# A change to a kernel

A Trainium2 kernel in raw Bass. Each change is traced through the code before it is run; then its result is given, and at the end why.

## The inputs

From the reference program:

~~~python
D_MODEL = 2048
BATCH = 1
SEQ = 128
DEPTH = 1
DEC_BATCH = 1
DEC_SEQ = 512
PAST_LEN = 128
GRID_W = 64
DN_HEADS = 8
DN_DK = 128
DN_DV = 128
DN_CONV = 5
ML_HEADS = 4
ML_DK = 128
ML_DV = 256
CHUNK = 64
N_EXPERTS = 16
EC_CAPACITY = 2
D_EXPERT = 1024
N_MOD = 6
EPS = 1e-6
DN_QK = DN_HEADS * DN_DK
DN_V = DN_HEADS * DN_DV
ML_QK = ML_HEADS * ML_DK
ML_V = ML_HEADS * ML_DV
DN_CONV_CH = 2 * DN_QK + DN_V
IN_SIZES = (DN_QK, DN_QK, DN_V, DN_V, 2 * DN_HEADS, 2 * DN_HEADS,
            ML_QK, ML_QK, ML_V, ML_V, 2 * ML_HEADS, 2 * ML_HEADS,
            D_MODEL, D_MODEL)
D_IN = sum(IN_SIZES)
kernel_name = 'hybrid_deltanet_mlstm_ec_diffusion_step'
_drawn_inputs = setup_inputs
def setup_inputs(seed: int = 0) -> dict:
    key = jax.random.key(seed)
    ks = iter(jax.random.split(key, 40))
    f32 = jnp.float32
    D = D_MODEL
    def nrm(shape, scale):
        return jax.random.normal(next(ks), shape, f32) * scale
    def gain(shape):
        return 1.0 + nrm(shape, 0.02)
    dt = jnp.exp(jax.random.uniform(next(ks), (DEPTH, 2, DN_HEADS), f32, -6.9, -2.3))
    a_init = jax.random.uniform(next(ks), (DEPTH, 2, DN_HEADS), f32, 1.0, 16.0)
    f_bias = jax.random.uniform(next(ks), (DEPTH, 2, ML_HEADS), f32, 3.0, 6.0)
    return {
        'x_prompt': nrm((BATCH, SEQ, D), 1.0),
        'x_sample': nrm((DEC_BATCH, DEC_SEQ, D), 1.0),
        'state_dn': nrm((DEC_BATCH, DEPTH, 2, DN_HEADS, DN_DK, DN_DV), 0.1),
        'state_ml_c': nrm((DEC_BATCH, DEPTH, 2, ML_HEADS, ML_DK, ML_DV), 0.1),
        'state_ml_n': nrm((DEC_BATCH, DEPTH, 2, ML_HEADS, ML_DK), 0.1),
        'state_ml_m': nrm((DEC_BATCH, DEPTH, 2, ML_HEADS), 0.5),
        'c': nrm((DEC_BATCH, D), 1.0),
        'c_ctx': nrm((D,), 1.0),
        'w_mod': nrm((DEPTH, D, N_MOD * D), 0.5 * D ** -0.5),
        'b_mod': nrm((DEPTH, N_MOD * D), 0.02),
        'pre1_gain': gain((DEPTH, D)),
        'w_in': nrm((DEPTH, D, D_IN), D ** -0.5),
        'b_in': nrm((DEPTH, D_IN), 0.02),
        'dn_conv_w': nrm((DEPTH, DN_CONV, DN_CONV_CH), DN_CONV ** -0.5),
        'dn_a_log': jnp.log(a_init),
        'dn_dt_bias': dt + jnp.log(-jnp.expm1(-dt)),
        'dn_onorm': gain((DEPTH, DN_DV)),
        'ml_i_bias': nrm((DEPTH, 2, ML_HEADS), 0.1),
        'ml_f_bias': f_bias,
        'ml_onorm': gain((DEPTH, ML_HEADS, ML_DV)),
        'w_up_a': nrm((DEPTH, DN_V, D), DN_V ** -0.5),
        'w_up_b': nrm((DEPTH, ML_V, D), ML_V ** -0.5),
        'w_out': nrm((DEPTH, D, D), D ** -0.5),
        'post1_gain': gain((DEPTH, D)),
        'pre2_gain': gain((DEPTH, D)),
        'w_router': nrm((DEPTH, D, N_EXPERTS), D ** -0.5),
        'w_gate': nrm((DEPTH, N_EXPERTS, D, D_EXPERT), D ** -0.5),
        'w_up': nrm((DEPTH, N_EXPERTS, D, D_EXPERT), D ** -0.5),
        'w_down': nrm((DEPTH, N_EXPERTS, D_EXPERT, D), D_EXPERT ** -0.5),
        'post2_gain': gain((DEPTH, D)),
    }
def setup_inputs(seed=0):
    import zlib
    import numpy as np
    out = dict(_drawn_inputs(seed))
    spreads = {}
    factors = {'state_ml_c': 2.963,
     'state_ml_n': 4.22,
     'state_ml_m': 2.889,
     'ml_onorm': 4.866,
     'post1_gain': 3.479,
     'post2_gain': 8.0}
    for name, (base, spread) in spreads.items():
        noise = np.random.default_rng([zlib.crc32(name.encode()), seed]).standard_normal(out[name].shape)
        drawn = base * np.exp(spread * noise) if base else spread * noise
        out[name] = jnp.asarray(drawn.astype(out[name].dtype))
    for name, factor in factors.items():
        out[name] = (out[name] * factor).astype(out[name].dtype)
    return out
~~~

## The kernel

This version passes the check below. Parts that the changes do not touch are left out, as marked.

~~~python
from contextlib import ExitStack
import numpy as np
import concourse.bass as bass
from concourse import mybir
ALU = mybir.AluOpType
ACT = mybir.ActivationFunctionType
F32 = mybir.dt.float32
F32R = mybir.dt.float32r
BF16 = mybir.dt.bfloat16
U32 = mybir.dt.uint32
AX = mybir.AxisListType
P = 128
D = 2048
# ... lines 14 to 30 left out
N_TILES = 88
# ... lines 32 to 55 left out
class Bank:
# ... lines 57 to 59 left out
        self.before = {name: n for n, name in enumerate(names)}
    def wait_free(self, eng, step, fill):
        wait(eng, self.emptied, self.before[step, fill])
    def wait_filled(self, eng, step, fill):
        wait(eng, self.filled, self.before[step, fill] + 1)
    def wait_emptied(self, eng, step, fill):
        wait(eng, self.emptied, self.before[step, fill] + 1)
class Chip:
    def __init__(self, sem, ins, outs, scratch):
        self.sem = sem
# ... lines 70 to 76 left out
        self.d_proj, self.d_x1, self.d_h2, self.d_y, self.d_rows = (
            scratch[n] for n in ("d_proj", "d_x1", "d_h2", "d_y", "d_rows"))
# ... lines 79 to 94 left out
MOD_GROUPS = 6
N_MOD_LOADS = MOD_GROUPS * KT
HALF_T, HALF_K = T // 2, KT // 2
N_CLASSIC = 29
PAIR_TILE = 28
N_PAIRS = (N_TILES - PAIR_TILE) // 2
EARLY_MODS = 2 * KT + 8
B11, T3, T1, T2, B21, T4, B22 = range(7)
MOD_AFTER = (B11, T2)
# ... lines 104 to 124 left out
def part_number(p, j):
    return 7 * p + j
def phase_front(nc, k):
# ... lines 128 to 131 left out
    with ExitStack() as mem:
        def sb(name, shape, dt=F32):
            return mem.enter_context(nc.sbuf_tensor(name, shape, dt))
        rows = sb("mod_rows", [P, 512])
        ssq, root, rstd = (sb(n, [P, TT]) for n in ("x_ssq", "x_root", "x_rstd"))
        bias_step = sb("bias_step", [P, N_PAIRS])
# ... lines 138 to 147 left out
        PARTS = ("x0", "x1", "x2", "x3", "b21", "b12", "b11")
# ... lines 149 to 152 left out
        mod_slot, = overlay(mem, [("mod_slot", [P, D], F32)])
# ... lines 154 to 159 left out
        w_hi, w_lo = (w_hi0, w_hi1), (w_lo0, w_lo1)
        a_hi, a_lo = ([[h[:, r, HALF_K * c:HALF_K * (c + 1), :] for c in range(2)] for r in range(2)]
                      for h in (k.h_hi, k.h_lo))
        s4_hi, s4_lo = a_hi[1][0], a_lo[1][0]
        s4_sum = k.h_lo_sum[:, 1, 0:HALF_K, :]
        left = {B11: (a_hi[0][0], a_lo[0][0]), T3: (s3_hi[:], s3_lo[:]), T1: (s1_hi[:], s1_lo[:]),
                T2: (s2_hi[:], s2_lo[:]), B21: (a_hi[0][1], a_lo[0][1]), T4: (a_hi[1][1], a_lo[1][1]),
                B22: (s4_hi, s4_lo)}
        place_of = {B22: 0, T1: 1, T2: 2, T4: 3}
        def part_place(p, j):
            return {B21: 4, T3: 5, B11: 6}[j] if j in (B21, T3, B11) else (place_of[j] + p) % 4
        def part(p, j):
            return sums[part_place(p, j)]
# ... lines 173 to 178 stand in the diff
        CUT = CHUNKS[0][1] - NP_TOK
        taken = [0]
        def carve(width):
            a = taken[0]
            taken[0] += width
            return x_tok[:].rearrange("p t n -> p (t n)")[:, a:a + width]
        raw = [carve(RAW) for b in range(2)]
        cv = carve(CV)
        sl = [carve(T) for b in range(2)]
        sq, rt = carve(T), carve(T)
        gm = carve(T)[0:48]
        cond = k.cond
        s = {n: k.sem(n) for n in ("chan_in", "const_in", "rowp_in", "cond_ready", "rows_zeroed", "x_rooted", "x_normed",
                                   "x_turned", "mod_used", "mod_copied", "mod_turned", "mod_stored", "a1_ready",
                                   "h_affine", "h_high", "h_low", "win_high", "win_low", "proj_summed", "evac", "conv",
                                   "silu", "sq", "ones", "root", "normed", "gates_read", "gates_turned", "raw_zeroed",
                                   "vec_ready", "vec_turned", "vec_copied", "gates_copied", "s_sum", "s_high", "s_low",
# ... lines 196 to 201 stand in the diff
        stored = k.proj_stored = [k.sem(f"proj_stored{b}") for b in range(2)]
        bank = [[k.bank[2 * b], k.bank[2 * b + 1]] for b in range(2)]
        x_sample, x_prompt = k.bank[4:6], k.bank[6:8]
        bank_a, bank_c, bank_d, bank_b = k.bank[2], k.bank[3], k.bank[0], k.bank[1]
        part_bank = {B11: bank_a, T3: bank_c, T1: bank_d, T2: bank_b, B21: bank_a, T4: bank_c, B22: bank_d}
        def mod_sum(g):
            return k.bank[3 * g] if g < 2 else k.bank[7 - 2 * (g % 2)]
        def mod_turn(g):
            return k.bank[2] if g < 2 else k.bank[6]
        def wait_landed(eng, place):
            eng.wait_ge(landed[place % FRONT_SLOTS], 16 * (place // FRONT_SLOTS + 1))
        GROUP_END = {(KT * (g + 1) - EARLY_MODS - 1) // len(MOD_AFTER): g for g in range(2, MOD_GROUPS)}
        def columns_of(rows_ap, r0, r1):
# ... lines 215 to 217 left out
        with nc.Block() as block:
            @block.sync
            def _(sp):
                sp.dma_start(k.chan[:], k.d_chan).then_inc(s["chan_in"], 16)
                sp.dma_start(k.const[:], k.d_const).then_inc(s["const_in"], 16)
                for place, (kind, n) in enumerate(FRONT_LOADS):
                    slot = place % FRONT_SLOTS
                    if place >= FRONT_SLOTS:
                        old, m = FRONT_LOADS[place - FRONT_SLOTS]
                        sp.wait_ge(s["mod_used" if old == "mod" else "win_low"], m + 1)
                    if kind == "mod":
                        sp.dma_start(ring[slot][:], k.d_wmod[n]).then_inc(landed[slot], 16)
                    else:
                        sp.dma_start(ring[slot][:], k.d_win[tile_of(n)].rearrange("p k n -> p (k n)")
                                     ).then_inc(landed[slot], 16)
# ... lines 233 to 236 left out
                def load_mod(c):
                    if EARLY_MODS + c < N_MOD_LOADS:
                        sp.wait_ge(s["mod_used"], EARLY_MODS + c)
                        sp.dma_start(mod_slot[:], k.d_wmod[EARLY_MODS + c]).then_inc(s["slot_in"], 16)
                sp.wait_ge(s["win_low"], N_CLASSIC - 2)
                load_part(0, T3, "b12_in")
                sp.wait_ge(s["win_low"], N_CLASSIC - 1)
                load_part(0, B11, "b11_in")
                sp.wait_ge(s["win_low"], N_CLASSIC)
                load_part(0, B22, "b22_in")
                sp.wait_ge(s["s_low"], 3)
                load_part(0, B21, "b21_in")
                sp.wait_ge(s["proj_summed"], N_CLASSIC)
                load_mod(0)
                for p in range(N_PAIRS):
                    for j, sem in ((B11, "b11_in"), (T3, "b12_in"), (T1, "b22_in"), (T2, None), (B21, "b21_in")):
                        if p + 1 < N_PAIRS and sem:
                            sp.wait_ge(s["part_summed"], part_number(p, j) + 1)
# ... lines 255 to 260 stand in the diff
                for b in range(2):
                    sp.wait_ge(s["out_made"], MADE * N_PAIRS - 1 + b)
                    sp.dma_start(k.d_proj[N_TILES - 2 + b], ob[b][:]).then_inc(k.last_stored, 16)
            @block.gpsimd
            def _(pool):
                pool.memset(rows[:], 0.0)
                pool.drain().then_inc(s["rows_zeroed"], 1)
                for kk in range(KT):
                    pool.wait_ge(s["h_affine"], kk + 1)
                    pool.tensor_copy(k.h_hi[:, :, kk, :], h32[kk % 2][:].rearrange("p (r t) -> p r t", r=2)
                                     ).then_inc(s["h_high"], 1)
                for n in range(N_TILES - 2):
                    p = (n - PAIR_TILE) // 2
# ... lines 274 to 288 left out
                    pool.dma_start(k.d_proj[n], ob[n % 2][:]).then_inc(stored[n % 2], 16)
                for b in range(2):
                    pool.wait_ge(stored[b], 16 * (N_TILES // 2 - 1))
            @block.tensor
            def _(pe):
                pe.sem_inc(s["ones"], 1)
                def mod_products(q, tile):
# ... lines 296 to 301 left out
                    mm.then_inc(s["mod_used"], 1)
# ... lines 303 to 306 left out
                def late_mod_chunk(c):
                    if EARLY_MODS + c < N_MOD_LOADS:
                        pe.wait_ge(s["slot_in"], 16 * (c + 1))
                        mod_products(EARLY_MODS + c, mod_slot)
# ... lines 311 to 352 left out
                def part_products(p, j):
                    m = part_number(p, j)
# ... lines 355 to 363 left out
                    mm.then_inc(s["part_summed"], 1)
# ... lines 365 to 403 left out
                for p in range(N_PAIRS):
# ... lines 405 to 408 left out
                    part_products(p, B11)
# ... lines 410 to 440 left out
            def wait_store(eng, n):
                wait(eng, stored[n % 2], 16 * (n // 2))
            @block.scalar
            def _(act):
# ... lines 445 to 459 left out
                def copy_mod(g):
                    act.wait_ge(s["mod_used"], KT * (g + 1))
# ... lines 462 to 491 left out
                def roots(n):
                    act.wait_ge(s["ones"], n + 2)
                    act.wait_ge(s["normed"], n + 1)
                    sc, bi = k.chan[:, V_L2S + n:V_L2S + n + 1], k.chan[:, V_L2B + n:V_L2B + n + 1]
                    act.activation(rt[:, 0:NP_TOK], k.bank[5][:, 0:P], ACT.Sqrt, bias=bi, scale=sc)
                    act.activation(rt[:, NP_TOK:T], k.bank[4][:], ACT.Sqrt, bias=bi, scale=sc
# ... lines 498 to 545 left out
                def part_high(p, j):
                    m = part_number(p, j)
                    if m >= HI_SLOTS:
                        act.wait_ge(s["part_summed"], m - HI_SLOTS + 1)
                    if j in (B11, B21, B22):
                        act.wait_ge(s[{B11: "b11_in", B21: "b21_in", B22: "b22_in"}[j]], 16 * (p + 1))
# ... lines 552 to 570 left out
                for p in range(N_PAIRS):
                    na = PAIR_TILE + 2 * p
                    act.wait_ge(s["part_summed"], part_number(p, B11) + 1)
# ... lines 574 to 585 left out
                    for j in range(7):
                        m = part_number(p, j) + HI_SLOTS
                        if m < 7 * N_PAIRS:
# ... lines 589 to 594 left out
                        if j == B11 and p - 1 in GROUP_END:
# ... lines 596 to 598 left out
            def _(dve):
# ... lines 600 to 608 left out
                def store_mod(g):
                    dve.wait_ge(s["mod_turned"], g + 1)
                    src = mod_turn(g)[:].rearrange("p (u j c) -> p u j c", u=4, j=4)
                    for part_ in (0, 1) if g < 2 else (g,):
                        j0, jn, m0 = (2 * part_, 2, part_ * KT + 8 * g) if g < 2 else (0, 4, part_ * KT)
                        add = dve.tensor_tensor(
                            k.modT[:, m0:m0 + 4 * jn, :].rearrange("p (j u) c -> p u j c", j=jn),
                            src[:, :, j0:j0 + jn, 0:2],
                            k.chan[:, V_BMOD + m0:V_BMOD + m0 + 4 * jn].rearrange("p (j u) -> p u j", j=jn).unsqueeze(3)
# ... lines 618 to 695 left out
                def t_sum(p, j):
                    out = part(p, j)[:]
                    if j == T1:
                        dve.wait_ge(s["b12_in"], 16 * (p + 1))
                        dve.wait_ge(s["b11_in"], 16 * (p + 1))
                        combine(out, b12[:], b11[:], ALU.subtract).then_inc(s["t_sum"], 1)
# ... lines 702 to 709 left out
                def split_low(m):
                    if m < 7 * N_PAIRS:
# ... lines 712 to 728 left out
                dve.wait_ge(s["mod_used"], EARLY_MODS)
# ... lines 730 to 749 left out
                for p in range(N_PAIRS):
# ... lines 751 to 753 left out
                    nxt = p + 1 < N_PAIRS
                    split_low(part_number(p, B11) + HI_SLOTS)
                    if p == 0:
                        combine(s4_sum, full(a_hi[0][1]), full(s2_hi[:]), ALU.subtract)
                    split_low(part_number(p, T3) + HI_SLOTS)
# ... lines 759 to 761 left out
                    split_low(part_number(p, T1) + HI_SLOTS)
                    dve.wait_ge(s["part_summed"], part_number(p, T2) + 1)
# ... lines 764 to 781 left out
                    split_low(part_number(p, T2) + HI_SLOTS)
# ... lines 783 to 791 left out
                    dve.wait_ge(s["part_summed"], part_number(p, B21) + 1)
# ... lines 793 to 802 left out
                    split_low(part_number(p, B21) + HI_SLOTS)
                    dve.wait_ge(s["part_summed"], part_number(p, T4) + 1)
                    dve.tensor_tensor(c21, shaped(bank_c[:, 0:HALF_T]), c21, ALU.add).then_inc(s["out_made"], 1)
                    if nxt:
                        t_sum(p + 1, T2)
                    split_low(part_number(p, T4) + HI_SLOTS)
                    dve.wait_ge(s["part_summed"], part_number(p, B22) + 1)
# ... lines 810 to 818 left out
                    split_low(part_number(p, B22) + HI_SLOTS)
# ... lines 820 to 823 left out
A_FILLS = [["kT", "G", "KK", *first] + [f"{x}{s}" for s in LEVELS[1:]] + ["XTend", "KS", "P", "O"]
           for x, first in (("Y", ["XY1"]), ("XT", []))]
FIRST_STEP, LAST_STEP = 0, TT - 1
DN_LEFT_OUT = {FIRST_STEP: ("QS", "KS"), LAST_STEP: ("kT", "S")}
B_FILLS = [["vT", "QK"] + [f"XY{s}" for s in LEVELS[1:]] + ["QS", "S"], ["vT", "QK", "QS", "S"]]
def columns(ap, s, other, heads=P):
    if s == P // 2:
        return bass.AP(ap.tensor, ap.offset + (s if other else 0), [list(ap.ap[0]), [heads, 4], [1, s]])
    pair = [s, 2] if other else [3 * s, 2]
    return bass.AP(ap.tensor, ap.offset + (s if other else 0),
                   [list(ap.ap[0]), [heads, 4], [4 * s, P // (4 * s)], pair, [1, s]])
def phase_deltanet(nc, k):
    with ExitStack() as mem:
        def sb(name, shape):
# ... lines 838 to 845 stand in the diff
        Y = [sb(f"Y{p}", [P, 4, P]) for p in range(2)]
        strip = [[sb(f"LT_level{s}_{p}", [P, 4, P]) for s in LEVELS] for p in range(2)]
# ... lines 848 to 855 stand in the diff
        QUADS = [(q, q % 2, 4 * (q // 2)) for q in range(4)]
        x24, e24, l24, gg = (mem.enter_context(nc.sbuf_tensor(n, [P, TT, 24], F32)) for n in (
            "gate_x", "gate_e", "gate_l", "gate_gg"))
        al = sb("gate_al", [P, 16])
        bf, ba, bp = (k.sem(n) for n in ("gates_by_vector", "gates_by_scalar", "gates_by_tensor"))
# ... lines 861 to 866 stand in the diff
            lower_upper = bass.AP(both.tensor, both.offset, [list(both.ap[0]), [P, 4], [2 * s, P // (2 * s)],
                                                             [4 * P + s, 2], [1, s]])
            cells = dict(b=P // (2 * s), two=2)
            mask = k.level(n).rearrange("p (b two s) -> p b two s", **cells).unsqueeze(1)
            return eng.tensor_tensor(strip[p][n][:].rearrange("p h (b two s) -> p h b two s", **cells), lower_upper,
                                     mask.to_broadcast([P, 4, P // (2 * s), 2, s]), ALU.mult)
        def steps(eng, body):
            for step in range(TT):
                body(step, (step, (TT - step) % TT), min(step, 1))
        with nc.Block() as block:
# ... lines 877 to 886 stand in the diff
                fetch(1, (1, TT - 1), 1, 0, 16, landed)
                B[2].wait_filled(sp, 0, "vT")
                B[3].wait_filled(sp, 0, "vT")
                fetch(1, (1, TT - 1), 0, 16, 24, v_landed)
                for d in range(2):
                    sp.wait_ge(used[d], 2)
                fetch(1, (1, TT - 1), 0, 0, 16, landed)
                sp.dma_start(k.ml_first[:], k.d_proj.rearrange("m p t -> p m t")[:, T_MLQ:T_MLQ + 16, 0:P]
                             ).then_inc(k.ml_first_in, 16)
                for step in range(2, TT):
                    for m0, m1, arrived in ((16, 24, v_landed), (0, 16, landed)):
                        for d in range(2):
                            if m0:
                                B[2 + d].wait_filled(sp, step - 1, "vT")
                            else:
                                sp.wait_ge(used[d], step * 2)
                            fetch(step, (step, TT - step), d, m0, m1, arrived)
                sp.wait_ge(k.rows_out, 16)
                sp.wait_ge(k.last_stored, 32)
                sp.wait_ge(prompt_done, 4)
                for q, d, h0 in QUADS:
                    sp.dma_start(k.o_sdn[d, h0:h0 + 4].rearrange("h p n -> p h n"), S[0][q][:]
# ... lines 909 to 911 left out
            def _(pool):
                pool.memset(k.o_dn[:], 0.0)
                for q in range(4):
                    pool.memset(S[0][q][:], 0.0)
# ... lines 916 to 925 left out
            def _(pe):
                def fill(bank, step, name, args, width=P):
                    bank.wait_free(pe, step, name)
                    for h in range(4):
                        terms = args(h)
                        for n, (lhs, rhs) in enumerate(terms):
                            mm = pe.matmul(bank.t[:, h * width:(h + 1) * width], lhs, rhs, start=(n == 0),
                                           stop=(n == len(terms) - 1))
                    mm.then_inc(bank.filled, 1)
                def turn(bank, step, name, src):
                    bank.wait_free(pe, step, name)
                    for h in range(4):
                        mm = pe.transpose(bank.t[:, h * P:(h + 1) * P], src(h), k.ident)
                    mm.then_inc(bank.filled, 1)
                def body(step, tiles, x):
                    read = (staged[0], staged[0]) if step == FIRST_STEP else staged
                    for q, d, h0 in QUADS:
                        arrivals = (landed[0], v_landed[0], 16) if step == FIRST_STEP else (
# ... lines 944 to 963 stand in the diff
                    for n, s in enumerate(LEVELS[1:], 1):
                        c = (n + 1) % 2
                        for p in range(2):
                            pe.wait_ge(even_ready[p], step * 7 + n)
                            if n > 1:
                                pe.wait_ge(carried[p], step * 6 + (n - 1))
                            pe.wait_ge(strips[p], step * 6 + n)
                            fill(A[2 * p], step, f"Y{s}", lambda h: [(strip[p][n][:, h, :], E[p][c][:, h, :])])
                            (A if n == 1 else B)[2 * p].wait_emptied(pe, step, f"XY{s // 2}")
                            turn(A[2 * p + 1], step, f"XT{s}", lambda h: O[p][c][:, h, :])
                        for p in range(2):
                            A[2 * p].wait_emptied(pe, step, f"Y{s}")
                            A[2 * p + 1].wait_emptied(pe, step, f"XT{s}")
                            fill(B[2 * p], step, f"XY{s}", lambda h: [(XT[2 * p][:, h, :], Y[p][:, h, :])])
                    for q, d, h0 in QUADS:
                        p = q // 2
                        pe.wait_ge(even_ready[p], step * 7 + 7) if d == 0 else B[2 * p].wait_emptied(pe, step, "XY64")
                        pe.wait_ge(carried[p], step * 6 + 6)
                        turn(A[q], step, "XTend", lambda h: (E, O)[d][p][0][:, h, :])
# ... lines 983 to 990 stand in the diff
                        else:
                            B[q].wait_filled(pe, step, "QK")
                            B[q].wait_emptied(pe, step, "vT")
                        pe.sem_inc(used[d], 1)
                        right = R if step > FIRST_STEP else vtok
                        fill(A[q], step, "P", lambda h: [(XT[q][:, h, :], right[q][:, h, :])])
                    for q, d, h0 in QUADS:
                        fill(A[q], step, "O", lambda h: [(sc[q][:, h, :], vn[q][:, h, :])])
                        if step < LAST_STEP:
                            fill(B[q], step, "S", lambda h: [(ktok[q][:, h, :], vs[q][:, h, :])])
                pe.wait_ge(bf, 2)
                for d, lhs in enumerate((k.tri[0], k.tri[1], k.ones)):
                    mm = pe.matmul(gate_bank[:, d * TT * 24:(d + 1) * TT * 24], lhs,
# ... lines 1004 to 1007 left out
            def _(act):
# ... lines 1009 to 1020 left out
                def body(step, tiles, x):
                    for q, d, h0 in QUADS:
                        if step < LAST_STEP:
                            A[q].wait_filled(act, step, "kT")
                            act.activation(ktok[q][:], h4(A[q].t[:]), ACT.Copy).then_inc(A[q].emptied, 1)
                        B[q].wait_filled(act, step, "vT")
                        act.activation(vtok[q][:], h4(B[q].t[:]), ACT.Copy).then_inc(B[q].emptied, 1)
                    for q, d, h0 in QUADS:
                        A[q].wait_filled(act, step, "G")
                        for h in range(4):
                            c = d * 8 + h0 + h
                            ex = act.activation(DT[q][:, h, :], A[q].t[:, h * P:(h + 1) * P], ACT.Exp,
# ... lines 1033 to 1045 left out
                    for q, d, h0 in QUADS:
                        A[q].wait_filled(act, step, "XTend")
                        act.activation(XT[q][:], h4(A[q].t[:]), ACT.Copy).then_inc(A[q].emptied, 1)
                    for q, d, h0 in QUADS:
                        A[q].wait_filled(act, step, "P")
                        for h in range(4):
                            c = d * 8 + h0 + h
# ... lines 1053 to 1060 left out
            def _(dve):
# ... lines 1062 to 1093 left out
                dve.tensor_tensor(k.bw[:], k.beta[:], k.wS[:], ALU.mult)
                dve.drain()
                dve.wait_ge(zeroed, 1)
                def carry(p, n):
                    s, b = LEVELS[n], n % 2
                    old, heads = (k.ident, 0) if n == 0 else (O[p][1 - b][:], P)
                    dve.tensor_copy(columns(E[p][b][:], s, True), columns(old, s, True, heads))
                    dve.tensor_copy(columns(O[p][b][:], s, False), columns(old, s, False, heads))
                def body(step, tiles, x):
                    if x == 1:
                        dve.wait_ge(state_in, 64)
                    for q, d, h0 in QUADS:
                        if d == 0:
                            B[q].wait_filled(dve, step, "vT")
                            carry(q // 2, 0)
                    for q, d, h0 in QUADS:
                        A[q].wait_filled(dve, step, "KK")
                        A[q].wait_emptied(dve, step, "G")
                        for h in range(4):
                            c = d * 8 + h0 + h
                            op = dve.scalar_tensor_tensor(
                                out=NT[q // 2][:, 1 - d, h, :], in0=A[q].t[:, h * P:(h + 1) * P],
                                scalar=col(k.beta[:], tiles[d], c, c + 1), in1=DT[q][:, h, :],
                                op0=ALU.mult, op1=ALU.mult)
                        op.then_inc(A[q].emptied, 1)
                        if d == 1:
                            dve.drain()
                            cut(dve, q // 2, 0).then_inc(first_strip[q // 2], 1)
                    for n, s in enumerate(LEVELS):
                        b = n % 2
                        for p in range(2):
                            bank = (A if n == 0 else B)[2 * p]
# ... lines 1126 to 1134 left out
                        if n == 0:
                            for q, d, h0 in QUADS:
                                B[q].wait_filled(dve, step, "QK")
                                dve.tensor_tensor(sc[q][:], h4(B[q].t[:]), DT[q][:], ALU.mult).then_inc(B[q].emptied, 1)
                    if step > FIRST_STEP:
                        for q, d, h0 in QUADS:
                            B[q].wait_filled(dve, step, "QS")
                            for h in range(4):
                                c = d * 8 + h0 + h
                                o = col(k.o_dn[:], tiles[d], (h0 + h) * P, (h0 + h + 1) * P)
                                op = dve.scalar_tensor_tensor(out=o, in0=B[q].t[:, h * P:(h + 1) * P],
                                                              scalar=col(k.eG[:], tiles[d], c, c + 1), in1=o,
                                                              op0=ALU.mult, op1=ALU.add)
                            op.then_inc(B[q].emptied, 1)
                            A[q].wait_filled(dve, step, "KS")
                            B[q].wait_emptied(dve, step, "vT")
                            for h in range(4):
                                c = d * 8 + h0 + h
                                op = dve.scalar_tensor_tensor(out=R[q][:, h, :], in0=A[q].t[:, h * P:(h + 1) * P],
                                                              scalar=col(k.neg_eG[:], tiles[d], c, c + 1),
                                                              in1=vtok[q][:, h, :], op0=ALU.mult, op1=ALU.add)
                            op.then_inc(A[q].emptied, 1)
                    dve.drain()
                    for q, d, h0 in QUADS:
# ... lines 1159 to 1161 left out
                        o = col(k.o_dn[:], tiles[d], h0 * P, (h0 + 4) * P)
                        dve.tensor_tensor(o, o, A[q].t[:], ALU.add).then_inc(A[q].emptied, 1)
                        if step < LAST_STEP:
                            B[q].wait_filled(dve, step, "S")
                            for h in range(4):
                                c = d * 8 + h0 + h
                                op = dve.scalar_tensor_tensor(out=S[x][q][:, h, :], in0=S[x][q][:, h, :],
                                                              scalar=col(k.eT[:], tiles[d], c, c + 1),
                                                              in1=B[q].t[:, h * P:(h + 1) * P], op0=ALU.mult,
                                                              op1=ALU.add)
                            op.then_inc(B[q].emptied, 1)
# ... lines 1173 to 1176 left out
M_FILLS = {"A": ["kT", "QK", "NP1", "NP3"], "B": ["v01", "NQ0", "NQ2", "S0", "S2"],
           "C": ["v23", "NQ1", "NQ3", "S1", "S3"], "D": ["Cbc", "Mbc", "NP0", "NP2"]}
ML_LEFT_OUT = {FIRST_STEP: [f"NQ{h}" for h in range(4)], LAST_STEP: ["kT"] + [f"S{h}" for h in range(4)]}
def phase_mlstm(nc, k):
    DA = DV_ML + 1
    with ExitStack() as mem:
        def sb(name, shape):
            return mem.enter_context(nc.sbuf_tensor(name, shape, F32))
# ... lines 1185 to 1187 left out
        ktok, ET, PT, kw = (dirs(n, [P, 4, P]) for n in ("ml_ktok", "expT", "pT", "kweighted"))
        vtok = dirs("ml_vtok", [P, 4, DA])
        nu = [dirs(f"numerator{b}_", [P, 4, DA]) for b in range(2)]
        S = [dirs(f"C{'ps'[x]}", [P, 4, DA]) for x in range(2)]
# ... lines 1192 to 1214 left out
        with nc.Block() as block:
            @block.sync
            def _(sp):
                def fetch(d, step):
                    tile = step if d == 0 or step == 0 else TT - step
                    sp.dma_start(staged2[step % 2][d][:], k.d_proj.rearrange("m p t -> p m t")[
                        :, T_MLQ:T_MLQ + 16, tile * P:(tile + 1) * P]).then_inc(landed2[step % 2][d], 16)
                for d in range(2):
                    fetch(d, 1)
                for d in range(2):
                    sp.dma_start(S[1][d][:, :, 0:DV_ML], k.d_smc[d].rearrange("h p n -> p h n")).then_inc(state_in, 16)
                    for h in range(4):
                        sp.dma_start(S[1][d][:, h, DV_ML:DA], k.d_smn[d, h:h + 1, :].rearrange("a p -> p a")
                                     ).then_inc(state_in, 16)
                for d in range(2):
                    fetch(d, 2)
                for g, t0 in ((k.z_gate, T_Z), (k.mo_gate, T_MO)):
                    sp.dma_start(g[:], k.d_proj[t0:t0 + 8].rearrange("m p t -> p m t")).then_inc(gates_in, 16)
                for step in range(3, TT):
                    for d in range(2):
                        bank[d]["A"].wait_filled(sp, step - 2, "NP3")
                        fetch(d, step)
                sp.wait_ge(gates_in, 32)
                sp.wait_ge(prompt_done, 1)
                for d in range(2):
                    sp.dma_start(k.o_smc[d].rearrange("h p n -> p h n"), S[0][d][:, :, 0:DV_ML]).then_inc(state_out, 16)
                    for h in range(4):
                        sp.dma_start(k.o_smn[d, h:h + 1, :].rearrange("a p -> p a"), S[0][d][:, h, DV_ML:DA]
# ... lines 1243 to 1246 left out
            def _(pool):
                for d in range(2):
                    pool.memset(vtok[d][:, :, DV_ML:DA], 1.0)
                    pool.memset(S[0][d][:], 0.0)
# ... lines 1251 to 1253 left out
            def _(pe):
                def body(step, tiles, x, buf, loads):
                    staged = staged2[buf] if step > FIRST_STEP else (k.ml_first, k.ml_first)
                    def carried_over(d, h):
                        b, fq = bank[d], "BC"[h % 2]
                        b[fq].wait_free(pe, step, f"NQ{h}")
                        pe.matmul(b[fq].t[:, 0:DA], staged[d][:, h, :], S[x][d][:, h, :], start=True,
                                  stop=True).then_inc(b[fq].filled, 1)
                    def within(d, h):
                        b, fp = bank[d], "DA"[h % 2]
                        b["A"].wait_emptied(pe, step, "QK")
                        b[fp].wait_free(pe, step, f"NP{h}")
                        pe.matmul(b[fp].t[:, 0:DA], PT[d][:, h, :], vtok[d][:, h, :], start=True, stop=True
# ... lines 1267 to 1272 left out
                    for d in range(2):
                        b = bank[d]
                        if step == FIRST_STEP:
# ... lines 1276 to 1278 left out
                        if step < LAST_STEP:
                            b["A"].wait_free(pe, step, "kT")
                            for h in range(4):
                                mm = pe.transpose(b["A"].t[:, h * P:(h + 1) * P], staged[d][:, 4 + h, :], k.ident)
                            mm.then_inc(b["A"].filled, 1)
                        for n, f in enumerate("BC"):
                            b[f].wait_free(pe, step, ("v01", "v23")[n])
                            for j in range(4):
                                mm = pe.transpose(b[f].t[:, j * P:(j + 1) * P], staged[d][:, 8 + 4 * n + j, :], k.ident)
                            mm.then_inc(b[f].filled, 1)
                    for d in range(2):
# ... lines 1290 to 1293 left out
                        b["A"].wait_free(pe, step, "QK")
                        for h in range(4):
                            mm = pe.matmul(b["A"].t[:, h * P:(h + 1) * P], staged[d][:, 4 + h, :], staged[d][:, h, :],
                                           start=True, stop=True)
                        mm.then_inc(b["A"].filled, 1)
                    if step > FIRST_STEP:
# ... lines 1300 to 1304 left out
                    else:
                        pe.wait_ge(zeroed, 1)
                        for d in range(2):
                            bank[d]["B"].wait_emptied(pe, step, "v01")
                            bank[d]["C"].wait_emptied(pe, step, "v23")
                    for h in range(4):
                        for d in range(2):
                            within(d, h)
                            if h < 2 and step > FIRST_STEP:
                                carried_over(d, h + 2)
                    for h in range(4 if step < LAST_STEP else 0):
                        for d in range(2):
# ... lines 1317 to 1319 left out
                            b[f].wait_free(pe, step, f"S{h}")
                            pe.matmul(b[f].t[:, 0:DA], kw[d][:, h, :], vtok[d][:, h, :], start=True, stop=True
# ... lines 1322 to 1324 left out
            def _(act):
# ... lines 1326 to 1333 left out
                def body(step, tiles, x, buf, loads):
                    for d in range(2):
                        b = bank[d]
                        if step < LAST_STEP:
                            b["A"].wait_filled(act, step, "kT")
                            wait(act, s[d]["kw"], step)
                            act.activation(ktok[d][:], h4(b["A"].t[:]), ACT.Copy).then_inc(b["A"].emptied, 1)
                        for n, f in enumerate("BC"):
                            b[f].wait_filled(act, step, ("v01", "v23")[n])
                            act.activation(vtok[d][:, 2 * n:2 * n + 2, 0:DV_ML],
# ... lines 1344 to 1353 left out
                    for d in range(2):
                        act.wait_ge(s[d]["enm"], step + 1)
                        if step > FIRST_STEP:
# ... lines 1357 to 1359 left out
                    for h in range(4):
                        for d in range(2):
                            if step > FIRST_STEP:
# ... lines 1363 to 1380 left out
            def _(dve):
# ... lines 1382 to 1410 left out
                def body(step, tiles, x):
# ... lines 1412 to 1426 left out
                    for d in range(2):
                        b = bank[d]
                        b["D"].wait_emptied(dve, step, "Mbc")
                        b["A"].wait_filled(dve, step, "QK")
                        dve.scalar_tensor_tensor(out=PT[d][:], in0=h4(b["A"].t[:]), scalar=K_SCALE, in1=ET[d][:],
                                                 op0=ALU.mult, op1=ALU.mult).then_inc(b["A"].emptied, 1)
# ... lines 1433 to 1437 left out
                    for h in range(4):
                        for d in range(2):
# ... lines 1440 to 1442 left out
                            if step == FIRST_STEP:
# ... lines 1444 to 1450 left out
                        if h == 1 and step < LAST_STEP:
                            for d in range(2):
                                dve.wait_ge(s[d]["scalars"], step + 1)
                                bank[d]["A"].wait_emptied(dve, step, "kT")
                                dve.tensor_scalar(wS[d][:], wS[d][:], K_SCALE, None, ALU.mult)
                            dve.drain()
                            for d in range(2):
                                dve.tensor_tensor(kw[d][:], ktok[d][:], per_head(wS[d][:], P), ALU.mult
                                                  ).then_inc(s[d]["kw"], 1)
                    for h in range(4 if step < LAST_STEP else 0):
                        for d in range(2):
                            f = bank[d]["BC"[h % 2]]
                            f.wait_filled(dve, step, f"S{h}")
                            dve.scalar_tensor_tensor(out=S[x][d][:, h, :], in0=S[x][d][:, h, :],
# ... lines 1465 to 1478 left out
def phase_branch_outputs(nc, k):
    with ExitStack() as mem:
        def sb(name, shape):
            return mem.enter_context(nc.sbuf_tensor(name, shape, F32))
# ... lines 1483 to 1487 left out
        ml_rooted, ml_rs_made, dn_scaled, ml_scaled, turned, read = (k.sem("bo_" + n) for n in (
            "ml_rooted", "ml_rs_made", "dn_scaled", "ml_scaled", "turned", "read"))
# ... lines 1490 to 1492 left out
        with nc.Block() as block:
# ... lines 1494 to 1523 left out
            def _(dve):
# ... lines 1525 to 1527 left out
                def gate(b, t):
                    y, g = ((k.yaT, k.z_gate), (k.ybT, k.mo_gate))[b]
                    for half in range(2):
# ... lines 1531 to 1543 left out
                        op.then_inc(read, 1)
# ... lines 1545 to 1556 left out
            def _(pe):
                for b, (o, scaled) in enumerate(((k.o_dn, dn_scaled), (k.o_ml, ml_scaled))):
                    for t in range(TT):
                        pe.wait_ge(scaled, t + 1)
                        for half in range(2):
                            n = 2 * TT * b + 2 * t + half
                            if n >= BANKS:
                                pe.wait_ge(read, n - BANKS + 1)
# ... lines 1565 to 1576 left out
def phase_merge(nc, k):
    def overlay(stack, specs):
        return [stack.enter_context(nc.sbuf_tensor(n, shape, dt)) for n, shape, dt in specs]
    with ExitStack() as mem:
# ... lines 1581 to 1608 left out
        s = {n: k.sem("mg_" + n) for n in (
            "w_high", "w_low", "tile_used", "half_used", "y_high", "y_low", "sig", "read", "merged", "out_filled", "evicted",
# ... lines 1611 to 1615 left out
        landed = [*k.merge_landed, k.sem("mg_landed2")]
# ... lines 1617 to 1631 left out
        with nc.Block() as block:
            @block.sync
            def _(sp):
                sp.dma_start(wr[:], k.d_wrouter).then_inc(s["wr_in"], 16)
                for n in range(2, MERGE_TILES):
                    if n >= 5:
                        sp.wait_ge(s["w_low"], n - 4)
                    sp.dma_start(slot(n), src_tile(n)).then_inc(landed[n % 3], 16)
# ... lines 1640 to 1644 left out
            def _(pool):
                pool.memset(zero[:], 0.0)
                pool.drain()
                for n in range(FIRST_TILES):
                    if n >= 2:
                        pool.wait_ge(s["read"], n - 1)
                    for j, t0 in enumerate((T_GA, T_GB)):
                        pool.dma_start(gt[n % 2][:, j, :], k.d_proj[t0 + n]).then_inc(gates_in[n % 2], 16)
# ... lines 1653 to 1676 left out
            def _(pe):
                def merge_tile(n):
                    u = n % 2
                    wh, wl = (a[u][:].rearrange("p (k n) -> p k n", n=P) for a in (w_hi, w_lo))
                    if n >= 2:
                        pe.wait_ge(s["w_low"], n - 1)
                        pe.wait_ge(s["read"], n - 1)
# ... lines 1684 to 1771 left out
            def _(act):
                def high(n):
                    act.wait_ge(landed[n % 3], 16 * (n // 3 + 1))
# ... lines 1775 to 1872 left out
            def _(dve):
# ... lines 1874 to 1881 left out
                def merge(n):
# ... lines 1883 to 1889 left out
                    op.then_inc(s["read"], 1)
# ... lines 1891 to 2029 left out
def phase_experts(nc, k):
# ... lines 2031 to 2034 left out
    with ExitStack() as mem:
        def sb(name, shape, dt=F32):
            return mem.enter_context(nc.sbuf_tensor(name, shape, dt))
        w, landed = k.expert_ring, k.expert_landed
# ... lines 2039 to 2067 left out
        with nc.Block() as block:
# ... lines 2069 to 2106 left out
            def _(pe):
                def turn_x(i, b, r):
                    if r == 0:
                        pe.wait_ge(s[f"xe_landed{b % 2}"], i * 16 + (16 * (b // 2) + 16))
                    first = isinstance(i, int) and 8 * i + 4 * b == 0
                    if not first:
                        pe.wait_ge(s["x_low"], i * 8 + (4 * b + r))
                    for j in range(4):
                        kk = 4 * r + j
                        mm = pe.transpose(x_bank(0 if first else 1, r)[:, j * P:j * P + CAP], xe[b % 2][:, kk * P:(kk + 1) * P],
# ... lines 2117 to 2125 left out
                def three(out, a_hi, a_lo, n, q, first, last):
                    hi, lo = w_hi[n][:, q, :], w_lo[n][:, q, :]
                    pe.matmul(out[0:CAP, :], a_hi, hi, start=first, stop=False)
# ... lines 2129 to 2174 left out
            def _(act):
                def high(n):
                    act.wait_ge(landed[n % NSLOT], 16 * (n // NSLOT + 1))
# ... lines 2178 to 2289 left out
def build(nc, ins, outs):
    with ExitStack() as ctx:
# ... lines 2292 to 2299 left out
        def sb(stack, name, shape, dt=F32):
            return stack.enter_context(nc.sbuf_tensor(name, shape, dt))
        scratch = {name: nc.dram_tensor(name, shape, F32).ap() for name, shape in (
            ("d_proj", [N_TILES, P, T]), ("d_x1", [T, D]), ("d_h2", [T, D]), ("d_y", [T, D]), ("d_rows", [8, D]))}
# ... lines 2304 to 2320 left out
        with ExitStack() as front:
# ... lines 2322 to 2336 left out
            k.ml_first = first_tile.enter_context(nc.sbuf_tensor("ml_first", [P, 16, P], F32, side="right"))
# ... lines 2338 to 2351 left out
            k.expert_ring = ring.enter_context(nc.sbuf_tensor("expert_ring", [P, EXP_SLOTS, D], F32, side="right"))
# ... lines 2353 to 2435 left out
~~~

## The check

Each version is built for the chip and then run in the instruction-level simulator with its race detector on. The run must end, and the outputs must be finite and agree with the reference within bounds. A version can fail by a data race, a semaphore race, a deadlock, NaN or inf, wrong values, a read of memory that it has not written, or a refusal by the build. The simulator fills memory that was never written with NaN and refuses most reads of bytes that still belong to an earlier tile.

## Change 1, to the kernel above

~~~diff
--- before.py
+++ after.py
@@ -173,6 +173,7 @@
         def part_lo(p, j):
             return lows[part_place(p, j)]
         b21, b12, b11 = sums[4:]
+        k.staged_qk0, k.staged_v0 = mod_slot[:].rearrange("p (m t) -> p m t", t=P), b11[:]
         RAW = T + 8
         CV = T + 4
         S_RAW, S_CV = NP_TOK + 6, NP_TOK + 4
@@ -196,6 +197,7 @@
                                    "b11_in", "b12_in", "b21_in", "b22_in", "t_sum", "part_high", "part_low",
                                    "part_summed", "p1_copied", "out_made", "slot_in", "gated_out")}
         k.rows_out, k.last_stored = k.sem("rows_out"), k.sem("last_stored")
+        k.keys_landed, k.values_landed = k.sem("dn_landed0"), k.sem("dn_v_landed0")
         vec_rows = rows[:, 0:P]
         landed = [k.sem(f"front_landed{b}") for b in range(FRONT_SLOTS)]
         x_landed = [k.sem(f"x_landed{t}") for t in range(TT)]
@@ -255,6 +257,14 @@
                             load_part(p + 1, B22 if j == T1 else j, sem)
                         if j in MOD_AFTER:
                             load_mod(2 * p + 1 + MOD_AFTER.index(j))
+                first = k.d_proj.rearrange("m p t -> p m t")
+                for b in range(2):
+                    sp.wait_ge(stored[b], 16 * 12)
+                sp.wait_ge(s["mod_used"], N_MOD_LOADS)
+                sp.dma_start(k.staged_qk0, first[:, 0:16, 0:P]
+                             ).then_inc(k.keys_landed, 16)
+                sp.wait_ge(s["part_summed"], part_number(N_PAIRS - 1, B11) + 1)
+                sp.dma_start(k.staged_v0, first[:, 16:24, 0:P]).then_inc(k.values_landed, 16)
                 sp.wait_ge(s["vec_copied"], 1)
                 sp.dma_start(k.d_rows.rearrange("v (k p) -> (v k) p", p=P), vec_rows).then_inc(k.rows_out, 16)
                 sp.wait_ge(k.rows_out, 16)
@@ -838,8 +848,17 @@
             return mem.enter_context(nc.sbuf_tensor(name, shape, F32))
         def quads(name):
             return [sb(f"{name}{q}", [P, 4, P]) for q in range(4)]
-        staged = [sb(f"dn_staged{d}", [P, 24, P]) for d in range(2)]
-        ktok, vtok, DT, sc = (quads(n) for n in ("ktok", "vtok", "decayT", "scoresT"))
+        vtok = [sb("vtok0", [P, 4, P])]
+        sb("dn_gap", [P, 48])
+        sb("dn_home_v0", [P, 8, P])
+        staged1 = sb("dn_staged1", [P, 24, P])
+        ktok = quads("ktok")
+        sb("dn_home_qk0", [P, 16, P])
+        qk_at, v_at = k.staged_qk0, k.staged_v0
+        staged = (lambda m0, m1: qk_at[:, m0:m1, :] if m1 <= 16 else v_at[:, m0 - 16:m1 - 16, :],
+                  lambda m0, m1: staged1[:, m0:m1, :])
+        vtok += [sb(f"vtok{q}", [P, 4, P]) for q in range(1, 4)]
+        DT, sc = (quads(n) for n in ("decayT", "scoresT"))
         XT, R, vn, vs = (quads(n) for n in ("XT", "R", "vnew", "vweighted"))
         NT = [sb(f"LT{p}", [P, 2, 4, P]) for p in range(2)]
         E, O = ([[sb(f"X_{n}{p}_{b}", [P, 4, P]) for b in range(2)] for p in range(2)] for n in ("even", "odd"))
@@ -848,8 +867,8 @@
         S = [[sb(f"S{'ps'[x]}{q}", [P, 4, P]) for q in range(4)] for x in range(2)]
         A = [Bank(k.bank[q], k.sem(f"dnA_filled{q}"), k.sem(f"dnA_emptied{q}"), A_FILLS[q % 2], DN_LEFT_OUT) for q in range(4)]
         B = [Bank(k.bank[4 + q], k.sem(f"dnB_filled{q}"), k.sem(f"dnB_emptied{q}"), B_FILLS[q % 2], DN_LEFT_OUT) for q in range(4)]
-        landed = [k.sem(f"dn_landed{d}") for d in range(2)]
-        v_landed = [k.sem(f"dn_v_landed{d}") for d in range(2)]
+        landed = [k.keys_landed, k.sem("dn_landed1")]
+        v_landed = [k.values_landed, k.sem("dn_v_landed1")]
         used = [k.sem(f"dn_stage_used{d}") for d in range(2)]
         zeroed, state_in, prompt_done, state_out = (k.sem(n) for n in ("dn_zeroed", "dn_state_in", "dn_prompt_done",
                                                                        "dn_state_out"))
@@ -861,6 +880,8 @@
         gate_bank = k.bank[7]
         first_strip, strips, even_ready, carried = ([k.sem(f"dn_{n}{p}") for p in range(2)]
                                            for n in ("first_strip", "strips", "even_ready", "carried"))
+        def one(tile, m):
+            return tile(m, m + 1)[:, 0, :]
         def cut(eng, p, n):
             s = LEVELS[n]
             both = NT[p][:]
@@ -877,10 +898,8 @@
             @block.sync
             def _(sp):
                 def fetch(step, tiles, d, m0, m1, arrived):
-                    sp.dma_start(staged[d][:, m0:m1, :], k.d_proj.rearrange("m p t -> p m t")[
+                    sp.dma_start(staged[d](m0, m1), k.d_proj.rearrange("m p t -> p m t")[
                         :, m0:m1, bass.ds(tiles[d] * P, P)]).then_inc(arrived[d], 16)
-                fetch(0, (0, 0), 0, 0, 16, landed)
-                fetch(0, (0, 0), 0, 16, 24, v_landed)
                 for q, d, h0 in QUADS:
                     sp.dma_start(S[1][q][:], k.d_sdn[d, h0:h0 + 4].rearrange("h p n -> p h n")).then_inc(state_in, 16)
                 fetch(1, (1, TT - 1), 1, 16, 24, v_landed)
@@ -944,20 +963,20 @@
                             landed[d], v_landed[d], 16 * (step + 1 - d))
                         pe.wait_ge(arrivals[0], arrivals[2])
                         if step < LAST_STEP:
-                            turn(A[q], step, "kT", lambda h: read[d][:, 8 + h0 + h, :])
+                            turn(A[q], step, "kT", lambda h: one(read[d], 8 + h0 + h))
                         pe.wait_ge(arrivals[1], arrivals[2])
                         if q == 3 and x == 0:
                             pe.wait_ge(bf, 3)
-                        turn(B[q], step, "vT", lambda h: read[d][:, 16 + h0 + h, :])
+                        turn(B[q], step, "vT", lambda h: one(read[d], 16 + h0 + h))
                     for q, d, h0 in QUADS:
                         A[q].wait_free(pe, step, "G")
                         c = d * 8 + h0
                         rows_of_columns(pe, k, A[q].t, k.G[:, tiles[d], c:c + 4], d).then_inc(A[q].filled, 1)
                     for q, d, h0 in QUADS:
-                        kh = lambda h: read[d][:, 8 + h0 + h, :]
+                        kh = lambda h: one(read[d], 8 + h0 + h)
                         fill(A[q], step, "KK", lambda h: [(kh(h), kh(h))])
                     for q, d, h0 in QUADS:
-                        fill(B[q], step, "QK", lambda h: [(read[d][:, 8 + h0 + h, :], read[d][:, h0 + h, :])])
+                        fill(B[q], step, "QK", lambda h: [(one(read[d], 8 + h0 + h), one(read[d], h0 + h))])
                     for p in range(2):
                         pe.wait_ge(first_strip[p], step + 1)
                         turn(A[2 * p], step, "XY1", lambda h: strip[p][0][:, h, :])
@@ -983,8 +1002,8 @@
                     pe.wait_ge(zeroed, 1) if x == 0 else pe.wait_ge(state_in, 64)
                     if step > FIRST_STEP:
                         for q, d, h0 in QUADS:
-                            fill(B[q], step, "QS", lambda h: [(staged[d][:, h0 + h, :], S[x][q][:, h, :])])
-                            fill(A[q], step, "KS", lambda h: [(staged[d][:, 8 + h0 + h, :], S[x][q][:, h, :])])
+                            fill(B[q], step, "QS", lambda h: [(one(staged[d], h0 + h), S[x][q][:, h, :])])
+                            fill(A[q], step, "KS", lambda h: [(one(staged[d], 8 + h0 + h), S[x][q][:, h, :])])
                     for q, d, h0 in QUADS:
                         if step > FIRST_STEP:
                             A[q].wait_filled(pe, step, "KS")
~~~

### Trace

1. Hunks in order.
 - Front allocation: `k.staged_qk0` views `mod_slot` as 16 tiles; `k.staged_v0` is `b11[:]`.
 - Front semaphores: `k.keys_landed` and `k.values_landed` are created here.
 - Front sync queue: after the pair loop, two waits on `stored`, one on `mod_used`, a DMA into `mod_slot`, a wait on `part_summed`, and a DMA into `b11`.
 - Deltanet allocation: `staged[0]` goes, replaced by `dn_home_v0`, `dn_home_qk0` and a 48-column gap; `vtok0`, `dn_staged1` and `ktok` change order.
 - Deltanet semaphores: entry 0 of `landed` and of `v_landed` is the front's.
 - `one`, `fetch`, the transposes, KK, QK, QS and KS index through lambdas; the two step-0 fetches go.

2. Shapes. `mod_slot` is `[P, D]` in F32, 2048 columns, so with t=128 the view is [128, 16, 128], 8192 bytes per partition. The source `first[:, 0:16, 0:P]` is [128, 16, 128]. The values source is [128, 8, 128]; `b11` holds half of K (HALF_K = 8) by one 128-column tile, 4096 bytes. Its exact declaration is left out, but `combine(out, b12[:], b11[:], ...)` and the half-K products agree with that size.

3. Have tiles 0 to 23 reached `d_proj` when the DMA reads them? The pool issues `pool.dma_start(k.d_proj[n], ob[n % 2][:]).then_inc(stored[n % 2], 16)`. Tiles 0, 2, ..., 22 are twelve increments on `stored[0]`, and 1, 3, ..., 23 twelve on `stored[1]`. The target 16 * 12 = 192 fits both.

4. Could part of a later store fill the count? The Trainium skill's DMA page warns that two DMAs in flight on one semaphore can pass a wait early. Here `wait_store(eng, n)` waits for 16 * (n // 2) before `ob[n % 2]` is refilled. For n = 24 that is 192, so tile 22 has landed before tile 24 can be made or stored. For n = 2 it is 16, for n = 84 it is 672. One store per parity is in flight, so 192 means twelve whole stores.

5. Is `mod_slot` free? KT is 16, so `N_MOD_LOADS` = 96 and `EARLY_MODS` = 40, leaving late chunks c = 0 to 55. `load_mod(0)` is followed by 2p+1 and 2p+2: p = 0 loads 1 and 2, p = 14 loads 29 and 30, p = 27 loads 55 while 56 fails the bound. The last load waits `mod_used` >= 95. The new DMA waits for 96, reached by `mm.then_inc(s["mod_used"], 1)` at the last matmul of chunk 55. TensorE matmuls complete in order, so its earlier reads are done too. No later trip writes the slot.

6. Is `b11` free? N_PAIRS = 30, so the target is 7 * 29 + 0 + 1 = 204, the last B11 product. The product consumes both its high and low halves, so the ScalarE and VectorE splits that read `b11` precede it. The other reader is `t_sum(p, T1)`, subtracting `b11` from `b12`. For pair 29 its call lies in left-out lines of the previous pair's body. The normal reload for p+1 uses the corresponding `part_summed` target at every trip: 1 for p = 0, 99 for p = 14, 197 for p = 28. No last-pair special case appears that moves T1 later; `if nxt` creates sums ahead of their pair. The hidden body of `load_part` cannot be checked, but the printed lines give no later reader.

7. Can the new waits stop the sync queue? At p = 29 the inner loop waits for nothing. All weights of pair 29 were issued at p = 28, and late modulation loads ended at p = 27. Therefore `stored`, `mod_used` = 96 and `part_summed` = 204 need nothing that sync issues afterwards. The `rows_out` transfer and the last two output stores come later, and product 204 precedes the final outputs. No cycle forms.

8. Do the semaphore targets still work? The two front DMAs raise keys and values to 16 each. At step 0 PE waits for 16 on both. At step 1 direction 0 needs 16 * 2 = 32, supplied by one front DMA and one fetch. At step 4 it needs 80, five transfers. Direction 1 needs 16 * step: 16, then 64, from its own semaphores. Removing both step-0 fetches exactly offsets the moved increments. `k.rows_out` and `k.last_stored` already show that a front semaphore is waited on in deltanet.

9. Can a step-1 fetch overwrite step-0 data early? Values for direction 0 follow `B[2].wait_filled` and `B[3].wait_filled` for `vT`; B[3] is the last of the four in-order transposes. Q and K follow `used[d] >= 2` for both directions. Those increments stand behind waits for QK on all quads. The second reload therefore follows the last step-0 read of keys and queries.

10. What protects the retained bytes after the front pool closes? The deltanet order is `vtok0` 2048 bytes, gap 192, `dn_home_v0` 4096, `staged1` 12288, `ktok` 8192, then `dn_home_qk0` 8192. The reserves start 24576 bytes apart. They are never accessed under their own names; `b11` and `mod_slot` supply the bytes under their original views. Net growth is only the 192-byte gap. Whether the reserves coincide with the old addresses rests on lines 138 to 159 and the base allocations, which are left out. The exact gap and interleaving fit a home for each old tile, but no printed address either proves or refutes it.

11. Does an unfinished last store from `ob` collide with a moved tensor? `last_stored` is waited late, so its source stays live over the boundary. The address of `ob` is left out; no printed line establishes a collision.

12. Lambda checks. `one(read[d], 8+h0+h)` selects m 8 to 15 and yields [128, 128]. V uses m 16 to 23, hence v_at 0 to 7. Query m is 0 to 7. `fetch` asks only for 0:16 or 16:24, so no slice straddles the two buffers. Direction 1 at step 0 reads through `staged[0]`, as before, and later through `staged1`. All are F32 SBUF operands of PE; every read has its landed wait ahead.

13. The riskiest access is the deltanet read through the old `mod_slot` and `b11` views. Front writes are ordered by `mod_used` 96 and `part_summed` 204, reads by the landed waits, and `dn_home_qk0` and `dn_home_v0` are meant to keep other data away. The printed synchronisation closes, so the forecast is a pass, with address placement the remaining risk.

Verdict before the run: it passes the check (chance of passing: 75 in 100).

### Result

The version failed with a data race.

~~~text
RaceCondition: Single-core race (core 0)
WRITE(LT0) without proper synchronization with prior op READ(out_rows1) that updates last_stored to 32, but this WRITE only waited on last_stored >= 0. The prior op is SDMA packets on HWDGE queue of SP (qSPDynamicHW) engines 0,1,2,3,4,5,6,7,8,9,10,11,12,13,14,15 (#251 on engine 0).
Prior Instruction I-553 :  SP DMACopy wait:S[out_made]>=210 out=[dt.float32@d_proj_set+7127040:[[640, 128], [1, 640]]] in=[dt.float32@out_rows1_set:[[640, 128], [1, 640]]] queue=qSPDynamicHW mode=Copy oob_is_err=True cce_op=AluOpType.bypass single_packet=False ant_dge_precooked=True  update:S[last_stored]+=16
Current Instruction I-15171 : DVE TensorScalarPtr wait:S[dnA_emptied0]>=2 out=[dt.float32@LT0_set+512:[[1024, 128], [1, 128]]] in=[dt.float32@bank0_set:[[512, 128], [1, 128]], dt.float32@beta_set:[[80, 128], [1, 1]], dt.float32@decayT0_set:[[512, 128], [1, 128]]] op0=AluOpType.mult reverse0=False op1=AluOpType.mult reverse1=False apply_transpose=False is_tensor_scalar_addr=False is_scalar_tensor_tensor=True is_tensor_tensor_scan=False negate_second_output=False 
~~~

## Trying a fix

The WRITE is VectorE's step-0 product into `LT0` at element 512 (`NT[0]`, `1 - d` = 1). The READ is the final front store from `out_rows1`, which raises `last_stored` to 32. Those bytes overlap. Before the change, both step-0 fetches were issued on SP after that store. Within a ring a later packet's write follows an earlier packet's read, so PE's wait for the 16 on `landed[0]` also ordered the store's reads, and VectorE inherited this through KK. Removing the fetches set the fault off: the replacements are issued before the store. SP alone waits for `last_stored` 32, late. PE must supply that wait before G and KK. There it also covers every later consumer-side write, while the kT and vT transposes can still start early.

~~~diff
--- before.py
+++ after.py
@@ -969,4 +969,6 @@
                             pe.wait_ge(bf, 3)
                         turn(B[q], step, "vT", lambda h: one(read[d], 16 + h0 + h))
+                    if step == FIRST_STEP:
+                        pe.wait_ge(k.last_stored, 32)
                     for q, d, h0 in QUADS:
                         A[q].wait_free(pe, step, "G")
~~~

G and KK are filled after both final stores finish, so `decayT`, `LT0` and what follows inherit the order. The count 32 is two whole transfers, neither depending on deltanet, so no deadlock is expected. The kT and vT copies and the first `carry` stay ahead of the wait; they come before the reported write and raised no race. The left-out addresses and a later fault in the retained views remain the risks. Chance of passing: 82 in 100.

The patched version passed the check.

The run confirms that a PE wait for `last_stored` 32 closes the reported race, and no second fault showed; the patched version was not run on a chip. It adds more order than the reported pair needs. "PE must supply that wait" is false: the failing write had passed G emptied, so G's first quad raised no race, and a VectorE wait before the `NT` writes orders the pair. Given up is G, KK and QK overlapping the final stores.

## Why change 1 failed

The rule is per ring: a later packet's write comes after an earlier packet's read. The removed fetches stood on SP behind the final stores, and each side has 128 partitions outermost, so by the Trainium skill's DMA page all 16 engines take part in both. Full fetch completion thus vouched for the stores' reads. On a chip nothing orders the unpatched pair either: a late store could send `LT0` values to `d_proj`.

The trace in hindsight. Step 11 asked the right question and dropped it: "no printed line establishes a collision". An unseen address was treated as closing the matter, though the step itself noted that `last_stored` is waited late. Step 8 checked only the counts: "Removing both step-0 fetches exactly offsets the moved increments". It did not ask what else those fetches ordered by their place on SP. No printed line of PE or VectorE waits for `last_stored`, so the order that the old fetches gave had no printed replacement. Step 8's remark about that semaphore is true, but the printed wait is on SP, ahead of the state outputs, and holds back no write of VectorE within deltanet. Step 13's "The printed synchronisation closes" was therefore false. The targets 192, 96 and 204 in steps 3 to 6 and the 192-byte growth in step 10 recount correctly.

To carry over. When a DMA is moved ahead of other DMAs on its queue, list which earlier transfers its completion used to vouch for, and check that every later reuse of their source buffers is still ordered after their reads, for example by a wait on their own semaphore or by the awaited completion of another DMA behind them on the same rings.
